# A change to a kernel

A Trainium2 kernel in Tile for eight cores. Each change is traced through the code before it is run; then its result is given, and at the end why.

## The inputs

From the reference program:

~~~python
D_MODEL = 2048
BATCH = 1
SEQ = 512
DEPTH = 1
CHUNK = 64
HEAD_DIM = 64
EPS = 1e-5
A_Q_HEADS = 16
A_KV_HEADS = 4
A_GROUP = A_Q_HEADS // A_KV_HEADS
A_WINDOW = 128
A_PREV_CHUNKS = A_WINDOW // CHUNK - 1
A_WIDTH = A_Q_HEADS * HEAD_DIM
A_KV_WIDTH = A_KV_HEADS * HEAD_DIM
B_HEADS = 16
B_PREV_CHUNKS = 8
B_REL_CLIP = 256
B_WIDTH = B_HEADS * HEAD_DIM
IN_WIDTH = A_WIDTH + 2 * A_KV_WIDTH + 3 * B_WIDTH
D_FF = 4 * D_MODEL
NEG_INF = -1e30
kernel_name = "gated_chunk_hybrid_swa_relbias_encoder"
_drawn_inputs = setup_float32
def setup_float32(seed: int = 0) -> dict:
    key = jax.random.key(0)
    ks = jax.random.split(key, 16)
    f32 = jnp.float32
    def w(k, shape, fan_in):
        return jax.random.normal(k, shape, f32) * (fan_in ** -0.5)
    return {
        "x": jax.random.normal(ks[0], (BATCH, SEQ, D_MODEL), f32),
        "norm_mix_g": 1.0 + 0.05 * jax.random.normal(ks[1], (DEPTH, D_MODEL), f32),
        "w_in": w(ks[2], (DEPTH, D_MODEL, IN_WIDTH), D_MODEL),
        "a_sinks": 0.5 * jax.random.normal(ks[3], (DEPTH, A_KV_HEADS, A_GROUP), f32),
        "b_rel_bias": 0.1 * jax.random.normal(ks[4], (DEPTH, B_HEADS, 2 * B_REL_CLIP + 1), f32),
        "w_branch_a": w(ks[5], (DEPTH, A_WIDTH, D_MODEL), A_WIDTH),
        "w_branch_b": w(ks[6], (DEPTH, B_WIDTH, D_MODEL), B_WIDTH),
        "w_gate": w(ks[7], (DEPTH, D_MODEL, 2 * D_MODEL), D_MODEL),
        "w_out": w(ks[8], (DEPTH, D_MODEL, D_MODEL), D_MODEL),
        "norm_mlp_g": 1.0 + 0.05 * jax.random.normal(ks[9], (DEPTH, D_MODEL), f32),
        "w_mlp_in": w(ks[10], (DEPTH, D_MODEL, D_FF), D_MODEL),
        "w_mlp_out": w(ks[11], (DEPTH, D_FF, D_MODEL), D_FF),
        "norm_final_g": 1.0 + 0.05 * jax.random.normal(ks[12], (D_MODEL,), f32),
    }
def setup_float32(seed=0):
    import zlib
    import numpy as np
    out = dict(_drawn_inputs(seed))
    spreads = {}
    factors = {'norm_mix_g': 4.055, 'a_sinks': 52.776, 'b_rel_bias': 8.0, 'norm_mlp_g': 2.921}
    for name, (base, spread) in spreads.items():
        noise = np.random.default_rng([zlib.crc32(name.encode()), seed]).standard_normal(out[name].shape)
        drawn = base * np.exp(spread * noise) if base else spread * noise
        out[name] = __import__('jax').numpy.asarray(drawn.astype(out[name].dtype))
    for name, factor in factors.items():
        out[name] = (out[name] * factor).astype(out[name].dtype)
    return out
def setup_inputs():
    return {k: jnp.asarray(v).astype(jnp.bfloat16) for k, v in setup_float32(0).items()}
~~~

## The kernel

This version passes the check below.

~~~python
import numpy as np
import concourse.bass as bass
import concourse.tile as tile
from concourse import mybir
dt = mybir.dt
BF, F32 = dt.bfloat16, dt.float32
AF = mybir.ActivationFunctionType
OP = mybir.AluOpType
AX = mybir.AxisListType
ALL = ("core_a", "core_b", "hbm")
NEG = -1.0e30
EPS = 1e-5
def input_shard_spec():
    return {
        "x": (None, ALL, None),
        "b_rel_bias": (None, ALL, None),
        "w_branch_a": (None, None, ALL),
        "w_branch_b": (None, None, ALL),
        "w_out": (None, None, ALL),
        "norm_mlp_g": (None, ALL),
        "w_mlp_in": (None, None, ALL),
        "w_mlp_out": (None, ALL, None),
    }
def _consts():
    import ml_dtypes
    p = np.arange(128)[:, None]
    q = np.arange(128)[None, :]
    j = np.arange(256)[None, :]
    ident = (p == q).astype(np.float32)
    pair = (p % 64 == q % 64).astype(np.float32)
    grp = (p % 16 == q % 16).astype(np.float32)
    dist = np.abs(p - j + 128).astype(np.float32)
    lo = np.where(p < 64, 64, 128)
    mask = np.where((j >= lo) & (j < lo + 128), 0.0, NEG).astype(np.float32)
    flip = (p + q == 127).astype(np.float32)
    c = np.concatenate([ident, pair, grp, dist, mask, flip], axis=1)
    slopes = (2.0 ** (-8.0 * np.arange(1, 17) / 16)).astype(np.float32)
    return c.astype(ml_dtypes.bfloat16), -slopes.reshape(1, 16)
def kernel(tc, ins, outs):
    nc = tc.nc
    out = outs[0]
    G = [list(range(8))]
    cnp, snp = _consts()
    c_dram = nc.inline_tensor(cnp, name="kconsts")
    s_dram = nc.inline_tensor(snp, name="kslopes")
    rext_d = nc.dram_tensor("rext_scratch", [2, 640], BF)
    x = ins["x"][0]
    w_in = ins["w_in"][0]
    w_gate = ins["w_gate"][0]
    from contextlib import ExitStack
    with ExitStack() as es:
        wp = es.enter_context(tc.sbuf_pool(name="wp", bufs=1))
        cp = es.enter_context(tc.sbuf_pool(name="cp", bufs=1))
        ap_ = es.enter_context(tc.sbuf_pool(name="actp", bufs=1))
        ps = es.enter_context(tc.psum_pool(name="ps", bufs=1))
        early = ExitStack()
        ep = early.enter_context(tc.sbuf_pool(name="ep", bufs=1))
        PE, SP, POOL = mybir.EngineType.PE, mybir.EngineType.SP, mybir.EngineType.Pool
        es.enter_context(tc.manual_schedule(engines={PE, SP, POOL}))
        def acc(shape, dtype=F32):
            return ps.tile(shape, dtype, name="bank", tag="bank", bufs=8)
        SYNC = mybir.DependencyInfo(mybir.DependencyClass.Sync, mybir.DependencyReason.DATA)
        paced = []
        def paced_load(dst, src, lag=2):
            d = nc.sync.dma_start(out=dst, in_=src)
            if len(paced) >= lag:
                tc.add_manual_dep(d.ins, paced[-lag].ins.name, SYNC, reason="pace")
            paced.append(d)
        xown = ep.tile([128, 1024], BF, name="xown")
        nc.sync.dma_start(out=xown[0:64], in_=x[:, 0:1024])
        nc.scalar.dma_start(out=xown[64:128], in_=x[:, 1024:2048])
        cst = cp.tile([128, 1024], BF, name="cst")
        nc.sync.dma_start(out=cst[:, 0:384], in_=c_dram[:, 0:384])
        pid = nc.partition_id()
        ident = cst[:, 0:128]
        grow = cp.tile([18, 128], BF, name="grow")
        nc.gpsimd.dma_start(out=grow[0:16], in_=ins["norm_mix_g"].rearrange("o (k p) -> (o k) p", p=128))
        nc.gpsimd.dma_start(out=grow[16:18], in_=ins["norm_mlp_g"].rearrange("o (k p) -> (o k) p", p=128))
        kvo = (pid // 2) * 64
        col = [(0, kvo + 1024, 64), (64, kvo + 1280, 64), (128, pid * 128, 128), (256, pid * 128 + 2560, 128),
               (384, pid * 128 + 1536, 128), (512, pid * 128 + 3584, 128)]
        wv = w_in.rearrange("(s j p) c -> j p s c", s=4, j=4, p=128)
        win = []
        for j in range(4):
            w = ep.tile([128, 4, 640], BF, name=f"win{j}")
            for (d0, s0, n) in col:
                nc.sync.dma_start(out=w[:, :, d0:d0 + n], in_=wv[j][:, :, bass.ds(s0, n)])
            win.append(w)
            if j == 0:
                tab = ep.tile([2, 513], BF, name="tab")
                nc.sync.dma_start(out=tab[:], in_=ins["b_rel_bias"][0])
            if j == 1:
                nc.sync.dma_start(out=cst[:, 384:1024], in_=c_dram[:, 384:1024])
        slope = cp.tile([128, 2], F32, name="slope")
        nc.sync.dma_start(out=slope[:], in_=s_dram[:, bass.ds(pid * 2, 2)].to_broadcast([128, 2]))
        sink_b = cp.tile([128, 2], BF, name="sink_b")
        nc.sync.dma_start(out=sink_b[:], in_=ins["a_sinks"].rearrange("o a b -> o (a b)")[:, bass.ds(pid * 2, 2)].to_broadcast([128, 2]))
        wg = wp.tile([128, 16, 2, 256], BF, name="wg")
        for ab in range(2):
            for hf in range(2):
                paced_load(wg[:, 8 * hf:8 * hf + 8, ab, :],
                           w_gate[1024 * hf:1024 * hf + 1024, bass.ds(pid * 256 + 2048 * ab, 256)].rearrange("(k p) c -> p k c", p=128))
        wbr = wp.tile([128, 2, 8, 256], BF, name="wbr")
        paced_load(wbr[:, 0], ins["w_branch_a"][0].rearrange("(k p) c -> p k c", p=128))
        paced_load(wbr[:, 1], ins["w_branch_b"][0].rearrange("(k p) c -> p k c", p=128))
        wo = wp.tile([128, 16, 256], BF, name="wo")
        for hf in range(2):
            paced_load(wo[:, 8 * hf:8 * hf + 8], ins["w_out"][0, 1024 * hf:1024 * hf + 1024].rearrange("(k p) c -> p k c", p=128))
        gf = cp.tile([128, 256], BF, name="gf")
        nc.sync.dma_start(out=gf[:], in_=ins["norm_final_g"].rearrange("(f o n) -> f o n", f=8, o=1).to_broadcast([8, 16, 256]))
        wmi = wp.tile([128, 16, 1024], BF, name="wmi")
        for kk in range(8):
            paced_load(wmi[:, 2 * kk:2 * kk + 2], ins["w_mlp_in"][0, 256 * kk:256 * kk + 256].rearrange("(k p) c -> p k c", p=128))
        wmo = wp.tile([128, 8, 2048], BF, name="wmo")
        for kk in range(8):
            paced_load(wmo[:, kk], ins["w_mlp_out"][0, 128 * kk:128 * kk + 128])
        rext = ep.tile([2, 640], BF, name="rext")
        nc.gpsimd.tensor_copy(rext[:, 0:256], tab[:, 512:513].to_broadcast([2, 256]))
        nc.gpsimd.tensor_copy(rext[:, 256:640], tab[:, 511:127:-1])
        nc.scalar.dma_start(out=rext_d[:, :], in_=rext[:])
        warm = ep.tile([128, 512], BF, name="warm")
        nc.vector.memset(warm[:], 0.0)
        tiny = cp.tile([128, 1], F32, name="tiny")
        nc.vector.memset(tiny[:], 1.0)
        epst = cp.tile([128, 1], F32, name="epst")
        nc.vector.memset(epst[:], EPS)
        nc.scalar.activation(tiny[:], tiny[:], AF.Sqrt)
        wps = acc([128, 512])
        for _ in range(9):
            nc.tensor.matmul(wps[:], lhsT=warm[:, 0:128], rhs=warm[:], start=True, stop=True)
        f32c = cp.tile([128, 256], F32, name="f32c")
        nc.vector.tensor_copy(f32c[:], cst[:, 128:384])
        pairm, grpm = f32c[:, 0:128], f32c[:, 128:256]
        ss2 = cp.tile([128, 2], F32, name="ss2")
        junk = ep.tile([128, 512], F32, name="junk")
        nc.scalar.activation(junk[:], xown[:, 0:512], AF.Square, accum_out=ss2[:, 0:1])
        junk2 = ep.tile([128, 512], F32, name="junk2")
        nc.vector.tensor_tensor_reduce(out=junk2[:], in0=xown[:, 512:1024], in1=xown[:, 512:1024], scale=1.0, scalar=0.0,
                                       op0=OP.mult, op1=OP.add, accum_out=ss2[:, 1:2])
        stp = acc([128, 1])
        for c in range(2):
            nc.tensor.matmul(stp[:], lhsT=pairm, rhs=ss2[:, c:c + 1], start=(c == 0), stop=(c == 1))
        rstd = cp.tile([128, 1], F32, name="rstd")
        nc.scalar.activation(rstd[:], stp[:], AF.Sqrt, scale=1.0 / 2048, bias=epst[:, 0:1])
        nc.vector.reciprocal(rstd[:], rstd[:])
        dhi = cp.tile([128, 128], BF, name="dhi")
        nc.vector.tensor_scalar_mul(dhi[:], ident, rstd[:, 0:1])
        dlo = cp.tile([128, 128], BF, name="dlo")
        nc.vector.scalar_tensor_tensor(out=dlo[:], in0=ident, scalar=rstd[:, 0:1], in1=dhi[:], op0=OP.mult, op1=OP.subtract)
        gps = acc([128, 18], BF)
        nc.tensor.transpose(gps[:], grow[:], ident[0:18, 0:18])
        gT = cp.tile([128, 4, 4], F32, name="gT")
        nc.vector.tensor_copy(gT[:], gps[:, 0:16].rearrange("p (s j) -> p j s", j=4))
        gm = cp.tile([128, 2], F32, name="gm")
        nc.vector.tensor_copy(gm[:], gps[:, 16:18])
        gmh = cp.tile([128, 2], F32, name="gmh")
        nc.vector.tensor_scalar_mul(gmh[:], gm[:], 0.5)
        xnT = [ap_.tile([128, 8, 4, 64], BF, name=f"xnT{j}", tag="ag", bufs=8) for j in range(4)]
        xo = []
        for j in range(4):
            tpx = acc([128, 2, 128])
            for b in range(2):
                xb = xown[:, 128 * (j + 4 * b):128 * (j + 4 * b) + 128]
                nc.tensor.matmul(tpx[:, b, :], lhsT=xb, rhs=dhi[:], start=True, stop=False)
                nc.tensor.matmul(tpx[:, b, :], lhsT=xb, rhs=dlo[:], start=False, stop=True)
            o = ep.tile([128, 4, 64], BF, name=f"xo{j}")
            nc.vector.tensor_tensor(o[:].rearrange("p (h b) t -> p h b t", h=2), tpx[:].rearrange("p b (h t) -> p h b t", h=2),
                                    gT[:, j].rearrange("p (h b) -> p h b", h=2).unsqueeze(3).to_broadcast([128, 2, 2, 64]), op=OP.mult)
            xo.append(o)
        with tc.collective(replica_groups=G, shared_outs=[t[:] for t in xnT], sems=4) as cc:
            for j in range(4):
                inc = cc.remote_dma_broadcast_einops(xnT[j][:], xo[j][:], remote_sem=cc.sems[j], repeat="R p k t -> S p R k t")
                cc.wait_inc(cc.sems[j], inc, acquire=[xnT[j][:]])
        def xn(k):
            return xnT[k % 4][:, :, k // 4, :]
        xrp = acc([128, 8, 128], BF)
        for b in range(8):
            nc.tensor.transpose(xrp[:, b, :], xown[:, 128 * b:128 * b + 128], ident)
        xrs = ep.tile([128, 2, 8, 64], BF, name="xrs")
        nc.scalar.copy(xrs[:], xrp[:].rearrange("p b (h t) -> p h b t", h=2))
        xT = cp.tile([128, 2, 512], BF, name="xT")
        xTv = xT[:].rearrange("p m (r t) -> p m r t", r=8)
        with tc.collective(replica_groups=G, shared_outs=[xT[:]], sems=1) as cc:
            inc = cc.remote_dma_broadcast_einops(xTv, xrs[:].rearrange("p h b t -> p (h b) t"), remote_sem=cc.sems[0],
                                                 rearrange="R p (S m) t -> S p m R t")
            cc.wait_inc(cc.sems[0], inc, acquire=[xT[:]])
        eb = cp.tile([128, 2, 512], BF, name="eb")
        hks = []
        for h in range(2):
            hk = ep.tile([128, 512], BF, name=f"hk{h}")
            nc.scalar.dma_start(out=hk[:], in_=bass.AP(rext_d, 640 * h, [[1, 128], [1, 512]]))
            hks.append(hk)
        def bias_tables():
            for h in range(2):
                ebp = acc([128, 512])
                nc.tensor.matmul(ebp[:], lhsT=cst[:, 896:1024], rhs=hks[h][:], start=True, stop=True)
                nc.scalar.copy(eb[:, h, :], ebp[:])
            nc.gpsimd.memset(eb[0:64, :, 448:512], NEG)
        ea = cp.tile([128, 2, 256], F32, name="ea")
        for h in range(2):
            nc.vector.scalar_tensor_tensor(out=ea[:, h, :], in0=cst[:, 384:640], scalar=slope[:, h:h + 1], in1=cst[:, 640:896],
                                           op0=OP.mult, op1=OP.add)
        sink = cp.tile([128, 2], F32, name="sink")
        nc.vector.tensor_copy(sink[:], sink_b[:])
        qa = cp.tile([128, 2, 512], BF, name="qa")
        qb = cp.tile([128, 2, 512], BF, name="qb")
        ka = cp.tile([128, 512], BF, name="ka")
        kb = cp.tile([128, 2, 512], BF, name="kb")
        vaT = ep.tile([128, 512], BF, name="vaT")
        vbT = ep.tile([128, 512], BF, name="vbT")
        accs = [acc([128, 512]) for _ in range(5)]
        for j in range(4):
            wj = win[j]
            for m in range(5):
                for k in range(4):
                    nc.tensor.matmul(accs[m][:], lhsT=wj[:, k, 128 * m:128 * m + 128],
                                     rhs=xnT[j][:, :, k, :], start=(j == 0 and k == 0), stop=(j == 3 and k == 3))
            if j == 2:
                bias_tables()
        pkv, pqa, pkb, pqb, pvb = accs
        def dup(dst, src, e0, e1):
            e0(dst[0:64], src)
            e1(dst[64:128], src)
        def act_mul(o, i):
            nc.scalar.mul(o, i, 0.125)
        def dve_mul(o, i):
            nc.vector.tensor_scalar_mul(o, i, 0.125)
        def split(dst, src):
            nc.scalar.copy(dst[0:64], src)
            nc.vector.tensor_tensor(dst[64:128], src, dst[0:64], op=OP.subtract)
        split(ka, pkv[0:64, :])
        nc.vector.tensor_copy(vaT[64:128, :], pkv[64:128, :])
        for h in range(2):
            dup(qa[:, h, :], pqa[64 * h:64 * h + 64, :], act_mul, dve_mul)
        for h in range(2):
            split(kb[:, h, :], pkb[64 * h:64 * h + 64, :])
        for h in range(2):
            dup(qb[:, h, :], pqb[64 * h:64 * h + 64, :], act_mul, dve_mul)
        nc.scalar.copy(vbT[:], pvb[:])
        va = cp.tile([128, 4, 64], BF, name="va")
        vb = cp.tile([128, 4, 128], BF, name="vb")
        vaTs, vbTs = vaT, vbT
        def v_transposes():
            tva = acc([128, 4, 64], BF)
            for t in range(4):
                nc.tensor.transpose(tva[:, t, :], vaTs[64:128, 128 * t:128 * t + 128], cst[64:128, 64:128])
            nc.vector.tensor_copy(va[:], tva[:])
            tvb = acc([128, 4, 128], BF)
            for t in range(4):
                nc.tensor.transpose(tvb[:, t, :], vbTs[:, 128 * t:128 * t + 128], ident)
            nc.scalar.copy(vb[:], tvb[:])
        xTg = cp.tile([128, 2, 512], F32, name="xTg")
        for m in range(2):
            nc.gpsimd.tensor_scalar_mul(xTg[:, m, :], xT[:, m, :], gm[:, m:m + 1])
        gate = ap_.tile([128, 2, 2, 512], BF, name="gate")
        def gate_steps():
            for m in range(2):
                for ab in range(2):
                    pg = acc([128, 512])
                    for k in range(16):
                        nc.tensor.matmul(pg[:], lhsT=wg[:, k, ab, 128 * m:128 * m + 128], rhs=xn(k), start=(k == 0), stop=(k == 15))
                        if k == 15:
                            nc.scalar.activation(gate[:, ab, m, :], pg[:], AF.Tanh, scale=0.5)
                        yield
        gs = gate_steps()
        def gates(n):
            for _ in range(n):
                next(gs, None)
        gates(3)
        v_transposes()
        early.close()
        att_stack = ExitStack()
        sp = att_stack.enter_context(tc.sbuf_pool(name="sp", bufs=2, reuse_waits="tile"))
        st = {}
        def scores(t):
            tok = slice(128 * t, 128 * t + 128)
            wa = 128 if t == 0 else 256
            wb = 128 * (t + 1)
            k0 = 128 * (t + 1) - wa
            mx = sp.tile([128, 4], F32, name="mx", bufs=4)
            sc = []
            for i in range(4):
                h = i % 2
                w = wa if i < 2 else wb
                q, e, ew = (qa, ea, 256) if i < 2 else (qb, eb, 512)
                rhs = ka[:, k0:k0 + w] if i < 2 else kb[:, h, 0:w]
                s_ps = acc([128, 512])
                nc.tensor.matmul(s_ps[:, 0:w], lhsT=q[:, h, tok], rhs=rhs, start=True, stop=True)
                s_sb = sp.tile([128, 512], F32, name="ssb", bufs=6)
                nc.vector.tensor_tensor_reduce(out=s_sb[:, 0:w], in0=s_ps[:, 0:w], in1=e[:, h, ew - w:ew], scale=1.0,
                                               scalar=sink[:, h:h + 1] if i < 2 else -3.0e38,
                                               op0=OP.add, op1=OP.max, accum_out=mx[:, i:i + 1])
                sc.append((s_sb, w))
            nm = sp.tile([128, 4], F32, name="nm", bufs=4)
            nc.vector.tensor_scalar_mul(nm[:], mx[:], -1.0)
            ds = sp.tile([128, 2], F32, name="dsink", bufs=4)
            nc.vector.tensor_tensor(ds[:], sink[:], nm[:, 0:2], op=OP.add)
            sm = sp.tile([128, 4], F32, name="sm", bufs=4)
            pbs = []
            for i in range(4):
                s_sb, w = sc[i]
                pb = sp.tile([128, 512], BF, name="pb", bufs=8)
                nc.scalar.activation(pb[:, 0:w], s_sb[:, 0:w], AF.Exp, bias=nm[:, i:i + 1], accum_out=sm[:, i:i + 1])
                pbs.append((pb, w // 128))
            esk = sp.tile([128, 2], F32, name="esk", bufs=4)
            nc.scalar.activation(esk[:], ds[:], AF.Exp)
            nc.vector.tensor_tensor(sm[:, 0:2], sm[:, 0:2], esk[:], op=OP.add)
            rinv = sp.tile([128, 4], F32, name="rinv", bufs=4)
            nc.vector.reciprocal(rinv[:], sm[:])
            st[t] = dict(pb=pbs, rinv=rinv, pT={})
        def ptrans(t, i):
            pb, nb = st[t]["pb"][i]
            pT_ps = acc([128, 4, 128], BF)
            for b in range(nb):
                nc.tensor.transpose(pT_ps[:, b, :], pb[:, 128 * b:128 * b + 128], ident)
            pT = sp.tile([128, 4, 128], BF, name="pT", bufs=6)
            if i % 2 == 0:
                nc.vector.tensor_copy(pT[:, 0:nb, :], pT_ps[:, 0:nb, :])
            else:
                nc.scalar.copy(pT[:, 0:nb, :], pT_ps[:, 0:nb, :])
            st[t]["pT"][i] = pT
        def pv(t, i):
            if i == 0:
                st[t]["o"] = acc([128, 4, 64])
            o_ps, nb, h = st[t]["o"], st[t]["pb"][i][1], i % 2
            for b in range(nb):
                kt = t + 1 - nb + b
                v = va[:, kt, :] if i < 2 else vb[:, kt, 64 * h:64 * h + 64]
                nc.tensor.matmul(o_ps[:, i, :], lhsT=st[t]["pT"][i][:, b, :], rhs=v, start=(b == 0), stop=(b == nb - 1))
            if i == 3:
                o_sb = sp.tile([128, 4, 64], BF, name="o_sb")
                nc.vector.tensor_tensor(o_sb[:], o_ps[:], st[t]["rinv"][:].unsqueeze(2).to_broadcast([128, 4, 64]), op=OP.mult)
                st[t]["osb"] = o_sb
        attT = [ap_.tile([128, 8, 2, 128], BF, name=f"attT{t}", tag="ag", bufs=8) for t in range(4)]
        aos = [cp.tile([128, 2, 128], BF, name=f"ao{t}") for t in range(4)]
        def otrans(t):
            tpo = acc([128, 2, 128], BF)
            for b in range(2):
                nc.tensor.transpose(tpo[:, b, :], st[t]["osb"][:, 2 * b:2 * b + 2, :].rearrange("p a d -> p (a d)"), ident)
            nc.vector.tensor_copy(aos[t][:], tpo[:])
        def send(cc, j, dst, src, repeat):
            inc = cc.remote_dma_broadcast_einops(dst, src, remote_sem=cc.sems[j], repeat=repeat)
            cc.wait_inc(cc.sems[j], inc, acquire=[dst])
        AGP = "R p m t -> S p R m t"
        scores(0)
        gates(4)
        scores(1)
        gates(2)
        with tc.collective(replica_groups=G, shared_outs=[a[:] for a in attT], sems=4) as cc:
            for t in range(4):
                ptrans(t, 0)
                ptrans(t, 1)
                gates(3)
                pv(t, 0)
                ptrans(t, 2)
                gates(3)
                pv(t, 1)
                ptrans(t, 3)
                gates(3)
                pv(t, 2)
                gates(1)
                pv(t, 3)
                if t < 2:
                    scores(t + 2)
                gates(3)
                otrans(t)
                send(cc, t, attT[t][:], aos[t][:], AGP)
        gates(64)
        att_stack.close()
        sp = es.enter_context(tc.sbuf_pool(name="sp2", bufs=2, reuse_waits="tile"))
        mgT = [ap_.tile([128, 8, 2, 128], BF, name=f"mgT{t}", tag="ag", bufs=8) for t in range(4)]
        with tc.collective(replica_groups=G, shared_outs=[a[:] for a in mgT], sems=4) as cc:
            for t in range(4):
                yp = acc([128, 2, 2, 128])
                for ab in range(2):
                    for m in range(2):
                        for r in range(8):
                            nc.tensor.matmul(yp[:, ab, m, :], lhsT=wbr[:, ab, r, 128 * m:128 * m + 128],
                                             rhs=attT[t][:, r, ab, :], start=(r == 0), stop=(r == 7))
                gy = sp.tile([128, 2, 2, 128], F32, name="gy")
                for ab in range(2):
                    nc.vector.scalar_tensor_tensor(out=gy[:, ab], in0=gate[:, ab, :, 128 * t:128 * t + 128], scalar=1.0,
                                                   in1=yp[:, ab], op0=OP.add, op1=OP.mult)
                mo = cp.tile([128, 2, 128], BF, name=f"mo{t}")
                nc.vector.tensor_tensor(mo[:], gy[:, 0], gy[:, 1], op=OP.add)
                send(cc, t, mgT[t][:], mo[:], AGP)
        hgT = [ap_.tile([128, 8, 2, 128], BF, name=f"hgT{t}", tag="ag", bufs=8) for t in range(4)]
        hsend = cp.tile([128, 4, 256], BF, name="hsend")
        hbs = {}
        def htrans(t):
            tph = acc([128, 2, 128], BF)
            for m in range(2):
                nc.tensor.transpose(tph[:, m, :], hbs[t][:, m, :], ident)
            nc.scalar.copy(hsend[:, t, :].rearrange("p (m c) -> p m c", m=2), tph[:])
        with tc.collective(replica_groups=G, shared_outs=[a[:] for a in hgT], sems=4) as cc:
            for t in range(4):
                tok = slice(128 * t, 128 * t + 128)
                hp = acc([128, 2, 128])
                for m in range(2):
                    for k in range(16):
                        nc.tensor.matmul(hp[:, m, :], lhsT=wo[:, k, 128 * m:128 * m + 128], rhs=mgT[t][:, k // 2, k % 2, :],
                                         start=(k == 0), stop=(k == 15))
                if t > 0:
                    htrans(t - 1)
                ho = cp.tile([128, 2, 128], BF, name=f"ho{t}")
                for m in range(2):
                    nc.vector.scalar_tensor_tensor(out=ho[:, m, :], in0=hp[:, m, :], scalar=gmh[:, m:m + 1], in1=xTg[:, m, tok],
                                                   op0=OP.mult, op1=OP.add)
                hb = sp.tile([128, 2, 128], BF, name="hb")
                nc.vector.scalar_tensor_tensor(out=hb[:], in0=hp[:], scalar=0.5, in1=xT[:, :, tok], op0=OP.mult, op1=OP.add)
                hbs[t] = hb
                send(cc, t, hgT[t][:], ho[:], AGP)
        hown = cp.tile([128, 4, 256], BF, name="hown")
        hss = cp.tile([128, 4], F32, name="hss")
        r2 = cp.tile([128, 4], F32, name="r2")
        uTs = {}
        def mlp_in(t):
            uT = sp.tile([128, 8, 128], BF, name="uT")
            for hf in range(2):
                up = acc([128, 4, 128])
                for mm in range(4):
                    m = 4 * hf + mm
                    for k in range(16):
                        nc.tensor.matmul(up[:, mm, :], lhsT=wmi[:, k, 128 * m:128 * m + 128], rhs=hgT[t][:, k // 2, k % 2, :],
                                         start=(k == 0), stop=(k == 15))
                ur = sp.tile([128, 4, 128], F32, name="ur")
                nc.scalar.activation(ur[:], up[:], AF.Relu)
                nc.vector.tensor_tensor(uT[:, 4 * hf:4 * hf + 4, :], ur[:], ur[:], op=OP.mult)
            uTs[t] = uT
        def own_h():
            with tc.collective(replica_groups=G, shared_outs=[hown[:]], sems=1) as cc:
                inc = cc.remote_dma_broadcast_einops(hown[:], hsend[:], remote_sem=cc.sems[0], rearrange="R (S p) t n -> S (R p) t n")
                cc.wait_inc(cc.sems[0], inc, acquire=[hown[:]])
            for t in range(4):
                jk = sp.tile([128, 256], F32, name="jk")
                nc.scalar.activation(jk[:], hown[:, t, :], AF.Square, accum_out=hss[:, t:t + 1])
        def own_r2():
            hsp = acc([128, 4])
            nc.tensor.matmul(hsp[:], lhsT=grpm, rhs=hss[:], start=True, stop=True)
            nc.vector.tensor_scalar(out=r2[:], in0=hsp[:], scalar1=1.0 / 2048, scalar2=EPS, op0=OP.mult, op1=OP.add)
            nc.vector.reciprocal(r2[:], r2[:])
        fins = {}
        def reduce_scatter(red, part, f):
            with tc.collective(replica_groups=G, shared_outs=[red], shared_ins=[part], sems=1, stream="rs") as cc:
                inc = cc.remote_dma_broadcast_einops(red, part, remote_sem=cc.sems[0],
                                                     reduce="R (S p) (f n) -> S (f p) n", op=OP.add, sizes={"p": 16, "f": f})
                cc.wait_inc(cc.sems[0], inc, acquire=[red], acquire_for_writing=[part])
        def mlp_out(t, mid=None):
            uT = uTs[t]
            red = sp.tile([128, 256], BF, name="red")
            part = sp.tile([128, 2048], BF, name="part")
            for n in range(4):
                yp = acc([128, 512])
                for k in range(8):
                    nc.tensor.matmul(yp[:], lhsT=uT[:, k, :], rhs=wmo[:, k, 512 * n:512 * n + 512], start=(k == 0), stop=(k == 7))
                if n % 2 == 0:
                    nc.scalar.copy(part[:, 512 * n:512 * n + 512], yp[:])
                else:
                    nc.vector.tensor_copy(part[:, 512 * n:512 * n + 512], yp[:])
                if mid is not None and n == 2:
                    mid()
                if t == 3:
                    reduce_scatter(red[32 * n:32 * n + 32, :], part[:, 512 * n:512 * n + 512], 2)
            if t < 3:
                reduce_scatter(red[:], part[:], 8)
            hf_ = sp.tile([128, 256], F32, name="hfin")
            nc.vector.scalar_tensor_tensor(out=hf_[:], in0=red[:], scalar=r2[:, t:t + 1], in1=hown[:, t, :], op0=OP.mult, op1=OP.add)
            jk = sp.tile([128, 256], F32, name="jk")
            fs = sp.tile([128, 1], F32, name="fs")
            nc.scalar.activation(jk[:], hf_[:], AF.Square, accum_out=fs[:])
            fins[t] = (hf_, fs)
        fos = {}
        def fin_norm(t):
            hf_, fs = fins[t]
            fp_ = acc([128, 1])
            nc.tensor.matmul(fp_[:], lhsT=grpm, rhs=fs[:], start=True, stop=True)
            fr = sp.tile([128, 1], F32, name="fr")
            nc.scalar.activation(fr[:], fp_[:], AF.Sqrt, scale=1.0 / 2048, bias=epst[:, 0:1])
            nc.vector.reciprocal(fr[:], fr[:])
            fo = sp.tile([128, 256], BF, name="fo")
            nc.vector.scalar_tensor_tensor(out=fo[:], in0=hf_[:], scalar=fr[:, 0:1], in1=gf[:], op0=OP.mult, op1=OP.mult)
            fos[t] = fo
        def fin_send(t):
            fin = sp.tile([128, 8, 256], BF, name="fin")
            with tc.collective(replica_groups=G, shared_outs=[fin[:]], sems=1, stream="fin") as cc:
                inc = cc.remote_dma_broadcast_einops(fin[:], fos[t][:], remote_sem=cc.sems[0], repeat="R (f p) n -> S (p f) R n", sizes={"f": 8})
                cc.wait_inc(cc.sems[0], inc, acquire=[fin[:]])
            nc.sync.dma_start(out=out[0, 128 * t:128 * t + 128, :].rearrange("(r p) (f n) -> (p f) r n", r=8, f=8), in_=fin[:])
        mlp_in(0)
        htrans(3)
        own_h()
        sq = sp.tile([128, 1], F32, name="sq")
        nc.scalar.activation(sq[:], hss[:, 3:4], AF.Sqrt)
        mlp_in(1)
        mlp_out(0, own_r2)
        mlp_in(2)
        mlp_out(1)
        fin_norm(0)
        fin_send(0)
        mlp_in(3)
        mlp_out(2, lambda: fin_norm(1))
        fin_send(1)
        mlp_out(3, lambda: fin_norm(2))
        fin_send(2)
        fin_norm(3)
        fin_send(3)
~~~

## The check

Each version is built for the chip and then run in the instruction-level simulator with its race detector on. The run must end, and the outputs must be finite and agree with the reference within bounds. A version can fail by a data race, a semaphore race, a deadlock, NaN or inf, wrong values, a read of memory that it has not written, or a refusal by the build. The simulator fills memory that was never written with NaN and refuses most reads of bytes that still belong to an earlier tile. Tile gives a tile its slot at its first write; tiles of one tag take their slots in the order in which the code first writes them, while other ready work may be reordered; a deadlock over slots is found when the kernel is built. The race detector takes semaphore waits and drains, with what follows from them, as order. Queue order serves between TensorE's matmuls and transposes, except in the row-tile case below; on another engine it does not order a compute instruction's write after an earlier compute instruction's read, whatever the distance. It also counts as data races, when nothing orders them, two engines on one PSUM bank and 32-partition quadrant, reads included; two matmuls from different row tiles of one tiling mode into one bank and quadrant; and two Pool instructions in which different Q7 cores both read or both write the same 16 partitions, the cores being counted from each operand's start partition. A wait on an engine's compute instruction covers its earlier compute instructions. Most reads of SBUF or PSUM bytes last written under another tensor's name are refused, padding included.

## Change 1, to the kernel above

~~~diff
--- before.py
+++ after.py
@@ -80,44 +80,16 @@
         col = [(0, kvo + 1024, 64), (64, kvo + 1280, 64), (128, pid * 128, 128), (256, pid * 128 + 2560, 128),
                (384, pid * 128 + 1536, 128), (512, pid * 128 + 3584, 128)]
         wv = w_in.rearrange("(s j p) c -> j p s c", s=4, j=4, p=128)
-        win = []
-        for j in range(4):
-            w = ep.tile([128, 4, 640], BF, name=f"win{j}")
-            for (d0, s0, n) in col:
-                nc.sync.dma_start(out=w[:, :, d0:d0 + n], in_=wv[j][:, :, bass.ds(s0, n)])
-            win.append(w)
-            if j == 0:
-                tab = ep.tile([2, 513], BF, name="tab")
-                nc.sync.dma_start(out=tab[:], in_=ins["b_rel_bias"][0])
-            if j == 1:
-                nc.sync.dma_start(out=cst[:, 384:1024], in_=c_dram[:, 384:1024])
-        slope = cp.tile([128, 2], F32, name="slope")
-        nc.sync.dma_start(out=slope[:], in_=s_dram[:, bass.ds(pid * 2, 2)].to_broadcast([128, 2]))
-        sink_b = cp.tile([128, 2], BF, name="sink_b")
-        nc.sync.dma_start(out=sink_b[:], in_=ins["a_sinks"].rearrange("o a b -> o (a b)")[:, bass.ds(pid * 2, 2)].to_broadcast([128, 2]))
-        wg = wp.tile([128, 16, 2, 256], BF, name="wg")
-        for ab in range(2):
-            for hf in range(2):
-                paced_load(wg[:, 8 * hf:8 * hf + 8, ab, :],
-                           w_gate[1024 * hf:1024 * hf + 1024, bass.ds(pid * 256 + 2048 * ab, 256)].rearrange("(k p) c -> p k c", p=128))
-        wbr = wp.tile([128, 2, 8, 256], BF, name="wbr")
-        paced_load(wbr[:, 0], ins["w_branch_a"][0].rearrange("(k p) c -> p k c", p=128))
-        paced_load(wbr[:, 1], ins["w_branch_b"][0].rearrange("(k p) c -> p k c", p=128))
-        wo = wp.tile([128, 16, 256], BF, name="wo")
-        for hf in range(2):
-            paced_load(wo[:, 8 * hf:8 * hf + 8], ins["w_out"][0, 1024 * hf:1024 * hf + 1024].rearrange("(k p) c -> p k c", p=128))
-        gf = cp.tile([128, 256], BF, name="gf")
-        nc.sync.dma_start(out=gf[:], in_=ins["norm_final_g"].rearrange("(f o n) -> f o n", f=8, o=1).to_broadcast([8, 16, 256]))
-        wmi = wp.tile([128, 16, 1024], BF, name="wmi")
-        for kk in range(8):
-            paced_load(wmi[:, 2 * kk:2 * kk + 2], ins["w_mlp_in"][0, 256 * kk:256 * kk + 256].rearrange("(k p) c -> p k c", p=128))
-        wmo = wp.tile([128, 8, 2048], BF, name="wmo")
-        for kk in range(8):
-            paced_load(wmo[:, kk], ins["w_mlp_out"][0, 128 * kk:128 * kk + 128])
-        rext = ep.tile([2, 640], BF, name="rext")
-        nc.gpsimd.tensor_copy(rext[:, 0:256], tab[:, 512:513].to_broadcast([2, 256]))
-        nc.gpsimd.tensor_copy(rext[:, 256:640], tab[:, 511:127:-1])
-        nc.scalar.dma_start(out=rext_d[:, :], in_=rext[:])
+        win = [ep.tile([128, 4, 640], BF, name=f"win{j}") for j in range(4)]
+        tab = ep.tile([2, 513], BF, name="tab")
+        def load_win(j, a, b):
+            for (d0, s0, n) in col[a:b]:
+                d = nc.sync.dma_start(out=win[j][:, :, d0:d0 + n], in_=wv[j][:, :, bass.ds(s0, n)])
+                if gate_ins:
+                    tc.add_manual_dep(d.ins, gate_ins[0], SYNC, reason="pace")
+        gate_ins = []
+        load_win(0, 0, 6)
+        load_win(1, 0, 3)
         warm = ep.tile([128, 512], BF, name="warm")
         nc.vector.memset(warm[:], 0.0)
         tiny = cp.tile([128, 1], F32, name="tiny")
@@ -126,7 +98,7 @@
         nc.vector.memset(epst[:], EPS)
         nc.scalar.activation(tiny[:], tiny[:], AF.Sqrt)
         wps = acc([128, 512])
-        for _ in range(9):
+        for _ in range(7):
             nc.tensor.matmul(wps[:], lhsT=warm[:, 0:128], rhs=warm[:], start=True, stop=True)
         f32c = cp.tile([128, 256], F32, name="f32c")
         nc.vector.tensor_copy(f32c[:], cst[:, 128:384])
@@ -156,23 +128,55 @@
         gmh = cp.tile([128, 2], F32, name="gmh")
         nc.vector.tensor_scalar_mul(gmh[:], gm[:], 0.5)
         xnT = [ap_.tile([128, 8, 4, 64], BF, name=f"xnT{j}", tag="ag", bufs=8) for j in range(4)]
-        xo = []
-        for j in range(4):
-            tpx = acc([128, 2, 128])
-            for b in range(2):
-                xb = xown[:, 128 * (j + 4 * b):128 * (j + 4 * b) + 128]
-                nc.tensor.matmul(tpx[:, b, :], lhsT=xb, rhs=dhi[:], start=True, stop=False)
-                nc.tensor.matmul(tpx[:, b, :], lhsT=xb, rhs=dlo[:], start=False, stop=True)
-            o = ep.tile([128, 4, 64], BF, name=f"xo{j}")
-            nc.vector.tensor_tensor(o[:].rearrange("p (h b) t -> p h b t", h=2), tpx[:].rearrange("p b (h t) -> p h b t", h=2),
-                                    gT[:, j].rearrange("p (h b) -> p h b", h=2).unsqueeze(3).to_broadcast([128, 2, 2, 64]), op=OP.mult)
-            xo.append(o)
         with tc.collective(replica_groups=G, shared_outs=[t[:] for t in xnT], sems=4) as cc:
             for j in range(4):
-                inc = cc.remote_dma_broadcast_einops(xnT[j][:], xo[j][:], remote_sem=cc.sems[j], repeat="R p k t -> S p R k t")
+                tpx = acc([128, 2, 128])
+                for b in range(2):
+                    xb = xown[:, 128 * (j + 4 * b):128 * (j + 4 * b) + 128]
+                    nc.tensor.matmul(tpx[:, b, :], lhsT=xb, rhs=dhi[:], start=True, stop=False)
+                    nc.tensor.matmul(tpx[:, b, :], lhsT=xb, rhs=dlo[:], start=False, stop=True)
+                o = ep.tile([128, 4, 64], BF, name=f"xo{j}")
+                last = nc.vector.tensor_tensor(o[:].rearrange("p (h b) t -> p h b t", h=2), tpx[:].rearrange("p b (h t) -> p h b t", h=2),
+                                        gT[:, j].rearrange("p (h b) -> p h b", h=2).unsqueeze(3).to_broadcast([128, 2, 2, 64]), op=OP.mult)
+                inc = cc.remote_dma_broadcast_einops(xnT[j][:], o[:], remote_sem=cc.sems[j], repeat="R p k t -> S p R k t")
                 cc.wait_inc(cc.sems[j], inc, acquire=[xnT[j][:]])
+        gate_ins.append(last.ins.name)
+        for _ in range(6):
+            nc.tensor.matmul(wps[:], lhsT=warm[:, 0:128], rhs=warm[:], start=True, stop=True)
+        nc.sync.dma_start(out=tab[:], in_=ins["b_rel_bias"][0])
+        load_win(1, 3, 6)
+        nc.sync.dma_start(out=cst[:, 384:1024], in_=c_dram[:, 384:1024])
+        load_win(2, 0, 6)
+        load_win(3, 0, 6)
+        slope = cp.tile([128, 2], F32, name="slope")
+        nc.sync.dma_start(out=slope[:], in_=s_dram[:, bass.ds(pid * 2, 2)].to_broadcast([128, 2]))
+        sink_b = cp.tile([128, 2], BF, name="sink_b")
+        nc.sync.dma_start(out=sink_b[:], in_=ins["a_sinks"].rearrange("o a b -> o (a b)")[:, bass.ds(pid * 2, 2)].to_broadcast([128, 2]))
+        wg = wp.tile([128, 16, 2, 256], BF, name="wg")
+        for ab in range(2):
+            for hf in range(2):
+                paced_load(wg[:, 8 * hf:8 * hf + 8, ab, :],
+                           w_gate[1024 * hf:1024 * hf + 1024, bass.ds(pid * 256 + 2048 * ab, 256)].rearrange("(k p) c -> p k c", p=128))
+        wbr = wp.tile([128, 2, 8, 256], BF, name="wbr")
+        paced_load(wbr[:, 0], ins["w_branch_a"][0].rearrange("(k p) c -> p k c", p=128))
+        paced_load(wbr[:, 1], ins["w_branch_b"][0].rearrange("(k p) c -> p k c", p=128))
+        wo = wp.tile([128, 16, 256], BF, name="wo")
+        for hf in range(2):
+            paced_load(wo[:, 8 * hf:8 * hf + 8], ins["w_out"][0, 1024 * hf:1024 * hf + 1024].rearrange("(k p) c -> p k c", p=128))
+        gf = cp.tile([128, 256], BF, name="gf")
+        nc.sync.dma_start(out=gf[:], in_=ins["norm_final_g"].rearrange("(f o n) -> f o n", f=8, o=1).to_broadcast([8, 16, 256]))
+        wmi = wp.tile([128, 16, 1024], BF, name="wmi")
+        for kk in range(8):
+            paced_load(wmi[:, 2 * kk:2 * kk + 2], ins["w_mlp_in"][0, 256 * kk:256 * kk + 256].rearrange("(k p) c -> p k c", p=128))
+        wmo = wp.tile([128, 8, 2048], BF, name="wmo")
+        for kk in range(8):
+            paced_load(wmo[:, kk], ins["w_mlp_out"][0, 128 * kk:128 * kk + 128])
         def xn(k):
             return xnT[k % 4][:, :, k // 4, :]
+        rext = ep.tile([2, 640], BF, name="rext")
+        nc.vector.tensor_copy(rext[:, 0:256], tab[:, 512:513].to_broadcast([2, 256]))
+        nc.vector.tensor_copy(rext[:, 256:640], tab[:, 511:127:-1])
+        nc.scalar.dma_start(out=rext_d[:, :], in_=rext[:])
         xrp = acc([128, 8, 128], BF)
         for b in range(8):
             nc.tensor.transpose(xrp[:, b, :], xown[:, 128 * b:128 * b + 128], ident)
@@ -414,9 +418,11 @@
         hss = cp.tile([128, 4], F32, name="hss")
         r2 = cp.tile([128, 4], F32, name="r2")
         uTs = {}
-        def mlp_in(t):
+        def mlp_in(t, mid=None):
             uT = sp.tile([128, 8, 128], BF, name="uT")
             for hf in range(2):
+                if mid is not None and hf == 1:
+                    mid()
                 up = acc([128, 4, 128])
                 for mm in range(4):
                     m = 4 * hf + mm
@@ -440,8 +446,8 @@
             nc.vector.tensor_scalar(out=r2[:], in0=hsp[:], scalar1=1.0 / 2048, scalar2=EPS, op0=OP.mult, op1=OP.add)
             nc.vector.reciprocal(r2[:], r2[:])
         fins = {}
-        def reduce_scatter(red, part, f):
-            with tc.collective(replica_groups=G, shared_outs=[red], shared_ins=[part], sems=1, stream="rs") as cc:
+        def reduce_scatter(red, part, f, stream="rs"):
+            with tc.collective(replica_groups=G, shared_outs=[red], shared_ins=[part], sems=1, stream=stream) as cc:
                 inc = cc.remote_dma_broadcast_einops(red, part, remote_sem=cc.sems[0],
                                                      reduce="R (S p) (f n) -> S (f p) n", op=OP.add, sizes={"p": 16, "f": f})
                 cc.wait_inc(cc.sems[0], inc, acquire=[red], acquire_for_writing=[part])
@@ -460,16 +466,21 @@
                 if mid is not None and n == 2:
                     mid()
                 if t == 3:
-                    reduce_scatter(red[32 * n:32 * n + 32, :], part[:, 512 * n:512 * n + 512], 2)
+                    reduce_scatter(red[32 * n:32 * n + 32, :], part[:, 512 * n:512 * n + 512], 2, f"rs{n}")
+                    if n == 2:
+                        fin_send(2)
             if t < 3:
                 reduce_scatter(red[:], part[:], 8)
+            reds[t] = red
+        def fin_h(t):
+            red = reds[t]
             hf_ = sp.tile([128, 256], F32, name="hfin")
             nc.vector.scalar_tensor_tensor(out=hf_[:], in0=red[:], scalar=r2[:, t:t + 1], in1=hown[:, t, :], op0=OP.mult, op1=OP.add)
             jk = sp.tile([128, 256], F32, name="jk")
             fs = sp.tile([128, 1], F32, name="fs")
-            nc.scalar.activation(jk[:], hf_[:], AF.Square, accum_out=fs[:])
+            nc.vector.tensor_tensor_reduce(out=jk[:], in0=hf_[:], in1=hf_[:], scale=1.0, scalar=0.0, op0=OP.mult, op1=OP.add, accum_out=fs[:])
             fins[t] = (hf_, fs)
-        fos = {}
+        fos, reds = {}, {}
         def fin_norm(t):
             hf_, fs = fins[t]
             fp_ = acc([128, 1])
@@ -492,15 +503,18 @@
         sq = sp.tile([128, 1], F32, name="sq")
         nc.scalar.activation(sq[:], hss[:, 3:4], AF.Sqrt)
         mlp_in(1)
-        mlp_out(0, own_r2)
-        mlp_in(2)
+        mlp_out(0)
+        mlp_in(2, own_r2)
+        fin_h(0)
         mlp_out(1)
+        fin_h(1)
         fin_norm(0)
         fin_send(0)
-        mlp_in(3)
-        mlp_out(2, lambda: fin_norm(1))
+        mlp_in(3, lambda: fin_norm(1))
         fin_send(1)
+        mlp_out(2)
+        fin_h(2)
         mlp_out(3, lambda: fin_norm(2))
-        fin_send(2)
+        fin_h(3)
         fin_norm(3)
         fin_send(3)
~~~

### Trace

1. Hunks in order.
 - Loads: win0 and half of win1 stay early. tab, the rest of win, cst[:, 384:1024], slope, sink_b, wg, wbr, wo, gf, wmi and wmo move after the xnT exchange, and the later win pieces get a manual dependency on `gate_ins[0]`.
 - Warm-up: 9 matmuls become 7, and 6 more into `wps` come later.
 - Exchange: the xo loop moves inside the collective.
 - rext: the copies move from Pool to Vector.
 - `mlp_in` gains `mid`.
 - `reduce_scatter` gains `stream`; t=3 uses "rs0" to "rs3", and `fin_send(2)` goes in after n=2.
 - `fin_h` is split out of `mlp_out`, with its square on Vector instead of ScalarE.
 - The tail is reordered.

2. Names in the load hunk. `load_win` reads `gate_ins`; `gate_ins = []` stands above `load_win(0, 0, 6)`, so the first two calls find an empty list and add no edge. `win[j]` exists for all four j. Coverage: win0 gets entries 0..5, win1 gets 0..2 and then 3..5, win2 and win3 get 0..5. The widths 64+64+128+128+128+128 make 640, so every column is written before `lhsT=wj[:, k, 128 * m:128 * m + 128]` reads it.

3. Can the gate form a cycle? SP keeps code order: xown, cst[:, 0:384], nine win pieces, tab, then the gated win1 pieces. The gate is the fourth xo multiply. It needs tpx (from xown, dhi, dlo) and gT (from grow and ident). grow comes on the gpsimd queue; xown and cst[:, 0:384] lead SP. dhi needs rstd, hence stp, ss2, pairm and f32c, which reads `cst[:, 128:384]`. Nothing in that chain comes from an SP instruction behind the gate, so the gate opens.

4. Does anything read a moved load before its new write? `tab` is read by the rext copies, now below its DMA. cst[:, 384:1024] feeds `ea` and `cst[:, 896:1024]` in `bias_tables`, and `cst[64:128, 64:128]` lies in the first part; all the late readers are below. slope is read in `ea`, sink_b in `sink`, wg in the gates, gf in `fin_norm`. All come later in the text.

5. rext on Vector: `rext[:, 0:256]` takes a broadcast of one element; `rext[:, 256:640]` takes `tab[:, 511:127:-1]`, 511 down to 128, 384 elements. Together they are 640. Source and destination are bf16 in SBUF from partition 0, legal on VectorE. The order copies, `rext_d` write, `hk` read is kept in the text. hk reads at most 640h+127+511 = 640h+638, inside the row. If Vector queued the rext copies ahead of the xo multiplies, tab's DMA stands before the gated loads on SP, so no loop arises.

6. PSUM slots. First writes: wps 0, stp 1, gps 2, tpx 3 to 6, xrp 7. The later six matmuls write wps again after the tpx tiles. Was slot 0 already handed on? The next tile to want a slot after these eight is accs[0], first written after those six in PE's code order, and `wps` stays live until its last accessor. `wps` is never read, and each write has `start=True`, so no value depends on it. At j=2 the five accs plus two ebp tiles make seven live banks against eight.

7. The exchange. For j=0 the trip is: tpx, xo0, broadcast to xnT[0], wait on sems[0]; the same for j=1, 2, 3 with sems[1..3]. Each semaphore has one broadcast and one wait. Could a wait for j=0 block what j=1 needs from a peer? Every core issues broadcast 0 without depending on its own wait 0, so wait 0 is met everywhere before broadcast 1 is required. `xo{j}` have separate names, so no slot is reused. The result is the same product.

8. `mid` places. `own_r2` runs in `mlp_in(2)` before the hf=1 bank; hss was written by `own_h` earlier, and `r2` is first read in `fin_h(0)`, after. `fin_norm(1)` runs in `mlp_in(3)`; fins[1] was set by `fin_h(1)`. `fin_norm(2)` runs at n=2 of `mlp_out(3)`; fins[2] was set just before that call. `fin_send(2)` follows it at the same n, so `fos[2]` exists. `reds` is bound by `fos, reds = {}, {}` before the first call.

9. Slots in sp2, two each.
 - red: red2 takes red0's, whose reader `fin_h(0)` is before `mlp_out(1)`; red3 takes red1's, read by `fin_h(1)`.
 - hfin: hf2 takes hf0's, last read in `fin_norm(0)`; hf3 takes hf1's, last read in `fin_norm(1)` in `mlp_in(3)`. Both reads precede the new writes.
 - uT: uT3 takes uT1's, finished in `mlp_out(1)`.
 - part: part2 waits for scatter 0, part3 for scatter 1, by `acquire_for_writing=[part]`.
 - fo: fo2 takes fo0's, sent; fo3 takes fo1's, sent.
 No tile waits for one that needs a later instruction.

10. hfin is now read only on Vector: does a write follow an unfinished read there? Queue order alone does not count. hf2 needs red2, whose scatter follows `fin_send(0)` in the order held for Pool, and that send waits for fo0, produced by the last read of hf0. The same chain through `fin_send(1)` and fo1 covers hf3. A semaphore path exists, taking the exchange to be issued on Pool; its issuing lines are left out.

11. The new square: `tensor_tensor_reduce` with in0 and in1 both hf_, F32, SBUF, add into `fs`. Same quadrant, legal, and the sum equals ScalarE's Square sum. `jk` slots last held ScalarE output or an earlier Vector square, and nothing reads them; the release of the earlier tile is Tile's.

12. Streams rs0 to rs3. Scatters of different streams may now be in flight together. Do their bytes meet? Destinations are red[0:32], [32:64], [64:96], [96:128]; sources are columns 512n to 512n+512. Shape: 128 = 8·16 rows and 512 = 2·256, giving 32 rows of 256, as the slice. The accumulating-DMA warning of the Trainium skill's DMA page concerns the same bytes; these are disjoint between streams. Each has `sems=1` and its own wait on `cc.sems[0]`. How stream names get semaphores, and whether their number is limited, is left out. red3's slot is reused across streams: red1 is read in `fin_h(1)` before, and `shared_outs=[red]` declares the destination.

13. Tail order. `fin_send(2)` stands between rs2 and rs3. fin2's slot waits for the out DMA of fin0 on SP, long issued; fos[2] needs a PE matmul placed before n=3. Every core has the same order, and each send stands before the wait that counts it, so no cross-core wait closes on itself. `fin_h(3)` reads red3 after all four acquires.

14. Weighing: no certain fault was met. The riskiest new accesses are the four scatters into one red tile, closed by `red[32 * n:32 * n + 32, :]` and a separate wait for each. What remains is the builder's handling of four new stream names, where a semaphore race or a refusal would show. The forecast is a pass.

Verdict before the run: it passes the check (chance of passing: 77 in 100).

### Result

The version passed the check.

## Why change 1 passed

A near version read memory that it had not written, or went out of bounds:

~~~text
concourse.bass_interp.WorkerFailure: Worker process crashed during simulation: 4 (exit code 1), 5 (exit code 1), 6 (exit code 1)
Worker 4 raised RuntimeError: Attempt to read data for sbuf tensor r2_1172 (id: 172) accessed memory that's uninitialized
(The other workers' errors are in this exception's `raised`, and on stderr.)
~~~

From that version to this one:

~~~diff
--- before.py
+++ after.py
@@ -472,4 +472,7 @@
             if t < 3:
                 reduce_scatter(red[:], part[:], 8)
+            reds[t] = red
+        def fin_h(t):
+            red = reds[t]
             hf_ = sp.tile([128, 256], F32, name="hfin")
             nc.vector.scalar_tensor_tensor(out=hf_[:], in0=red[:], scalar=r2[:, t:t + 1], in1=hown[:, t, :], op0=OP.mult, op1=OP.add)
@@ -478,5 +481,5 @@
             nc.vector.tensor_tensor_reduce(out=jk[:], in0=hf_[:], in1=hf_[:], scale=1.0, scalar=0.0, op0=OP.mult, op1=OP.add, accum_out=fs[:])
             fins[t] = (hf_, fs)
-        fos = {}
+        fos, reds = {}, {}
         def fin_norm(t):
             hf_, fs = fins[t]
@@ -503,5 +506,7 @@
         mlp_out(0)
         mlp_in(2, own_r2)
+        fin_h(0)
         mlp_out(1)
+        fin_h(1)
         fin_norm(0)
         fin_send(0)
@@ -509,5 +514,7 @@
         fin_send(1)
         mlp_out(2)
+        fin_h(2)
         mlp_out(3, lambda: fin_norm(2))
+        fin_h(3)
         fin_norm(3)
         fin_send(3)
~~~

It holds because `r2` is written before its first reader. Change 1 moves `own_r2` from `mlp_out(0, own_r2)` to `mlp_in(2, own_r2)`, which runs after `mlp_out(0)`. In the passing kernel, `mid()` wrote `r2` at n=2, before the `hf_` line at the end of the same `mlp_out(0)`; that call protected the read.

In the near version `own_r2` already sat in `mlp_in(2, own_r2)`, but the `hf_` line with `scalar=r2[:, t:t + 1]` still stood inside `mlp_out`. At t=0 it read `r2` before any code had written it. The message names that tensor: "sbuf tensor r2_1172 ... uninitialized". It does not name the reading instruction, but the only other reader of `r2` in the code is the reciprocal in `own_r2`, which follows the `tensor_scalar` that writes `r2`, so the read is that first `hf_` line.

In this version `def fin_h(t)` takes that read out of `mlp_out`, and `reds[t] = red` carries the scattered tile across. `fin_h(0)` is called after `mlp_in(2, own_r2)`, so the matmul, the `tensor_scalar` and the reciprocal that fill `r2` come first in the code, and Tile tracks the read against those writes. The later `fin_h` calls follow. The rule that a read of unwritten memory is refused comes from the check and the message.

On a chip. No chip run of this version is shown, and a pass in the simulator leaves that open.

The trace in hindsight. Step 8 decided it: "`r2` is first read in `fin_h(0)`, after". That is exactly the order the near version lacked. Step 14 ranked the four scatters as riskiest instead, though the near run shows the `r2` order was the fragile place.

Step 10 rested on a guess about where exchanges are issued, and step 12 left open how stream names get semaphores; the pass settles that this build and simulation accept rs0 to rs3, not the mechanism behind either.

To carry over. When a change moves the producer of a small statistic into a later callback, find every reader of that tensor and check that the first one is called after the callback runs.
